# A change to a kernel

A Trainium2 kernel in Tile. Each change is traced through the code before it is run; then its result is given, and at the end why.

## The inputs

From the reference program:

~~~python
D_MODEL = 2048
BATCH = 1
SEQ = 512
DEPTH = 1
CHUNK = 64
D_MIX = D_MODEL
D_HGRN = D_MIX // 2
HGRN_HEAD_DIM = 128
HGRN_HEADS = D_HGRN // HGRN_HEAD_DIM
D_SSM = D_MIX - D_HGRN
SSM_HEAD_DIM = 64
SSM_HEADS = D_SSM // SSM_HEAD_DIM
SSM_GROUPS = 4
SSM_HPG = SSM_HEADS // SSM_GROUPS
SSM_STATE = 128
SSM_CONV = 4
SSM_CONV_DIM = D_SSM + 2 * SSM_GROUPS * SSM_STATE
D_IN_PROJ = 4 * D_HGRN + D_SSM + SSM_CONV_DIM + SSM_HEADS
D_FF = 5632
FFN_CONV = 3
N_MOD = 6
EPS = 1e-6
DT_MIN = 1e-3
DT_MAX = 1e-1
A_MIN = 1.0
A_MAX = 16.0
kernel_name = 'hybrid_hgrn2_ssd_convffn_adaln'
_first_inputs = setup_inputs
_narrow_inputs = setup_inputs
~~~

The reference program's inputs, by name, type and shape:

~~~text
x: float32 [1, 512, 2048]
c: float32 [1, 2048]
w_mod: float32 [1, 2048, 12288]
b_mod: float32 [1, 12288]
norm1_w: float32 [1, 2048]
w_in: float32 [1, 2048, 7184]
hgrn_lb: float32 [2, 1024]
hgrn_gnorm_w: float32 [1, 1024]
ssd_conv_w: float32 [1, 4, 2048]
ssd_conv_b: float32 [1, 2048]
ssd_dt_bias: float32 [1, 16]
ssd_a_log: float32 [1, 16]
ssd_d: float32 [1, 16]
ssd_norm_w: float32 [1, 1024]
w_out: float32 [1, 2048, 2048]
norm2_w: float32 [1, 2048]
ffn_w_up: float32 [1, 2048, 11264]
ffn_conv_w: float32 [1, 3, 11264]
ffn_conv_b: float32 [1, 11264]
ffn_w_down: float32 [1, 5632, 2048]
final_norm_w: float32 [2048]
~~~

## The kernel

This version passes the check below. Parts that the changes do not touch are left out, as marked.

~~~python
from contextlib import ExitStack
import concourse.bass as bass
from concourse import mybir
from concourse._compat import with_exitstack
from concourse.masks import make_identity
F32 = mybir.dt.float32
F32R = mybir.dt.float32r
I8 = mybir.dt.int8
AF = mybir.ActivationFunctionType
ALU = mybir.AluOpType
PSUM = bass.MemoryType.PSUM
P = 128
S = 512
NT = S // P
D = 2048
KT = D // P
DH = 1024
HEADS = 8
GROUPS = 4
HPG = 4
HD = 64
DFF = 5632
NF = DFF // P
EPS = 1e-6
C_Q, C_F, C_V, C_G, C_Z, C_X, C_B, C_C, C_DT = 0, 1024, 2048, 3072, 4096, 5120, 6144, 6656, 7168
SEGMENTS = ((0, 0, 2), (1, 0, 2), (2, 0, 4), (1, 2, 6), (0, 2, 8), (2, 4, 10), (1, 6, 12), (None, 0, 16),
            (2, 10, 16), (0, 8, 16), (1, 12, 16))
LEVELS = (1, 2, 4, 8, 16, 32, 64)
@with_exitstack
def hybrid_block_kernel(
    ctx: ExitStack,
    tc,
    x, c, w_mod, b_mod, norm1_w, w_in, hgrn_lb, hgrn_gnorm_w, ssd_conv_w, ssd_conv_b,
    ssd_dt_bias, ssd_a_log, ssd_d, ssd_norm_w, w_out, norm2_w, ffn_w_up, ffn_conv_w,
    ffn_conv_b, ffn_w_down, final_norm_w, out,
):
    nc = tc.nc
    xd = x.rearrange("b s d -> (b s) d")
    outd = out.rearrange("b s d -> (b s) d")
    wmod, win, wout, wup, wdn = w_mod[0], w_in[0], w_out[0], ffn_w_up[0], ffn_w_down[0]
    cst = ctx.enter_context(tc.tile_pool(name="cst", bufs=1))
    big = ctx.enter_context(tc.tile_pool(name="big", bufs=15))
    wst = ctx.enter_context(tc.tile_pool(name="wst", bufs=5))
    modp = ctx.enter_context(tc.tile_pool(name="modp", bufs=2))
    tmp = ctx.enter_context(tc.tile_pool(name="tmp", bufs=9))
    sml = ctx.enter_context(tc.tile_pool(name="sml", bufs=3))
    psa = ctx.enter_context(tc.tile_pool(name="psa", bufs=6, space=PSUM))
    psm = ctx.enter_context(tc.tile_pool(name="psm", bufs=2, space=PSUM))
    uid = [0]
    def nm(s):
        uid[0] += 1
        return f"{s}_{uid[0]}"
    def E(dtype=F32, name="e", tag="e"):
        return big.tile([P, 2048], dtype, tag=tag, name=nm(name), bufs={"e": 13, "y": 2, "a": 2}[tag])
    def T(name="t", dtype=F32):
        return tmp.tile([P, 512], dtype, tag="t", name=nm(name))
    def ACC(name="acc"):
        return psa.tile([P, 512], F32, tag="acc", name=nm(name))
    def MIS(name="mis"):
        return psm.tile([P, 512], F32, tag="mis", name=nm(name))
    def SM(cols, name="s"):
        return sml.tile([P, cols], F32, tag=f"s{cols}", name=nm(name))
    def CT(shape, name, dtype=F32):
        return cst.tile(shape, dtype, tag=name, name=name)
    V, A, G, PE = nc.vector, nc.scalar, nc.gpsimd, nc.tensor
    def bc(ap, shape):
        return ap.unsqueeze(len(ap.shape)).broadcast_to(shape)
    ident = CT([P, P], "ident")
    make_identity(nc, ident)
    ones = CT([P, P], "ones")
    V.memset(ones, 1.0)
    tri = CT([P, P], "tri")
    G.affine_select(out=tri, in_=ones, pattern=[[1, P]], base=0, channel_multiplier=-1,
                    compare_op=ALU.is_ge, fill=0.0)
    tri64 = CT([P, P], "tri64")
    V.tensor_copy(out=tri64, in_=tri)
    V.memset(tri64[0:64, 64:128], 0.0)
    suf = CT([P, P], "suf")
# ... lines 79 to 82 left out
    V.tensor_copy(out=l1m[0:64, 0:64], in_=suf[0:64, 0:64])
    V.tensor_scalar(out=l1m[64:128, 64:128], in0=tri[64:128, 64:128], scalar1=-1.0, scalar2=None, op0=ALU.mult)
    expo = CT([P, 32], "expo")
    V.memset(expo, -0.5)
    def vec_rows(parts, name, q=nc.gpsimd):
        rows = T(name + "r")
        r = 0
        for ap, k in parts:
            q.dma_start(out=rows[r:r + k, 0:P], in_=ap)
            r += k
        return rows, r, name
    def vec_t(rows, n, name):
        ps = MIS()
        PE.transpose(out=ps[:, 0:n], in_=rows[0:n, 0:P], identity=ident[0:n, 0:n])
        t = CT([P, n], name)
        V.tensor_copy(out=t, in_=ps[:, 0:n])
        return t
    def r1(ap):
        return ap.rearrange("o (r p) -> (o r) p", p=P)
    def r2(ap):
        return ap.rearrange("o w (r p) -> (o w r) p", p=P)
    rows_c = vec_rows([(r1(c), KT)], "cT", nc.sync)
    cT = vec_t(*rows_c)
    csig = SM(KT)
    A.activation(out=csig, in_=cT, func=AF.Sigmoid)
    V.tensor_tensor(out=cT, in0=cT, in1=csig, op=ALU.mult)
    def wchunk(dram, k0, nk, pieces):
        raw = wst.tile([P, 2, 512], F32, tag="raw", name=nm("raw"))
        hi = wst.tile([P, 2, 512], F32R, tag="hi", name=nm("whi"), bufs=2)
        lo = wst.tile([P, 2, 512], F32R, tag="lo", name=nm("wlo"), bufs=2)
        o = w = 0
        parts = []
        for c0, n in pieces:
            nc.sync.dma_start(
                out=raw[:, 0:nk, o:o + n],
                in_=dram[k0 * P:(k0 + nk) * P, c0:c0 + n].rearrange("(k p) n -> p k n", p=P))
            if n < P:
                shp = [P, nk, HD // n, n]
                parts.append((hi[:, 0:nk, o:o + HD].rearrange("p k (r n) -> p k r n", n=n),
                              hi[:, 0:nk, o + HD:o + P].rearrange("p k (r n) -> p k r n", n=n),
                              raw[:, 0:nk, o:o + n].unsqueeze(2).broadcast_to(shp)))
            else:
                w = o + n
            o += n
        if w:
            parts.insert(0, (hi[:, 0:nk, 0:w], lo[:, 0:nk, 0:w], raw[:, 0:nk, 0:w]))
        with tc.high_priority(offset=600):
            for h_, l_, r_ in parts:
                A.copy(out=h_, in_=r_)
                V.tensor_tensor(out=l_, in0=r_, in1=h_.bitcast(F32), op=ALU.subtract)
        return hi, lo
    def mm3(ps, lh, ll, rh, rl, first, last):
        PE.matmul(out=ps, lhsT=lh, rhs=rh, start=first, stop=False)
        PE.matmul(out=ps, lhsT=lh, rhs=rl, start=False, stop=False)
        PE.matmul(out=ps, lhsT=ll, rhs=rh, start=False, stop=last)
    modT = CT([P, 64], "modT")
    MCOL = {0: 0, 1: 16, 3: 32, 4: 48}
    def mod_unit(part, j4):
        acc = modp.tile([P, 512], F32, tag="macc", name=nm("macc"))
        c0 = part * D + j4 * 512
        for q in range(8):
            m = wst.tile([P, 2, 512], F32, tag="raw", name=nm("m"))
            nc.sync.dma_start(out=m, in_=wmod[q * 256:(q + 1) * 256, c0:c0 + 512].rearrange("(k p) n -> p k n", p=P))
            for k in range(2):
                kt = 2 * q + k
                if kt == 0:
                    V.tensor_scalar(out=acc, in0=m[:, k, :], scalar1=cT[:, kt:kt + 1], scalar2=None, op0=ALU.mult)
                else:
                    V.scalar_tensor_tensor(out=acc, in0=m[:, k, :], scalar=cT[:, kt:kt + 1], in1=acc,
                                           op0=ALU.mult, op1=ALU.add)
            if q < 7:
                yield
        ps = MIS()
        if part in (2, 5):
            PE.matmul(out=ps, lhsT=ones, rhs=acc, start=True, stop=True)
            g = gates[part][:, j4 * 512:(j4 + 1) * 512]
            V.tensor_tensor(out=g, in0=g, in1=ps, op=ALU.add)
        else:
            for i in range(4):
                PE.matmul(out=ps[:, i:i + 1], lhsT=acc[:, i * P:(i + 1) * P], rhs=ones[:, 0:1], start=True, stop=True)
            k = 4 * j4
            o = MCOL[part] + k
            V.tensor_tensor(out=modT[:, o:o + 4], in0=ps[:, 0:4], in1=bT[:, part * 16 + k:part * 16 + k + 4],
                            op=ALU.add)
            if part == 4:
                V.scalar_tensor_tensor(out=modT[:, o:o + 4], in0=modT[:, o:o + 4], scalar=1.0, in1=n2T[:, k:k + 4],
                                       op0=ALU.add, op1=ALU.mult)
        yield
    bg = []
    rate, credit = [0], [0]
    def tick(n=None):
        credit[0] += rate[0] if n is None else n
        while credit[0] >= 1:
            credit[0] -= 1
            while bg:
                if next(bg[0], "end") == "end":
                    bg.pop(0)
                else:
                    break
    def mod_pair(j2):
        acc = modp.tile([P, 512], F32, tag="macc", name=nm("macc"))
        for q in range(8):
            m = wst.tile([P, 2, 512], F32, tag="raw", name=nm("m"))
# ... lines 186 to 208 left out
    gates = {}
    def gate_tile(part):
        g = E(name="gate", tag="a")
        nc.scalar.dma_start(out=g, in_=b_mod[0, part * D:(part + 1) * D].partition_broadcast(P))
        gates[part] = g
    def rstd_of(ssq, n, width):
        ms = SM(n, "ms")
        V.tensor_scalar(out=ms, in0=ssq, scalar1=1.0 / width, scalar2=EPS, op0=ALU.mult, op1=ALU.add)
        r = SM(n, "rstd")
        G.tensor_tensor(out=r, in0=ms, in1=expo[:, 0:n], op=ALU.pow)
        return r
    def rstd_bcast(rs):
        ps = MIS()
        for t in range(NT):
            PE.matmul(out=ps[:, t * P:(t + 1) * P], lhsT=rs[:, t:t + 1].broadcast_to([P, P]), rhs=ident,
                      start=True, stop=True)
        return ps
    def transposed_one(src, dst, k0, t, evac, ps, n=4):
        for j in range(n):
            PE.transpose(out=ps[:, j * P:(j + 1) * P], in_=src[:, (k0 + j) * P:(k0 + j + 1) * P], identity=ident)
        o = dst.rearrange("p (j s) -> p j s", j=4)[:, k0 % 4:k0 % 4 + n, t * P:(t + 1) * P]
        i = ps[:, 0:n * P].rearrange("p (j s) -> p j s", j=n)
        if evac % 2:
            A.copy(out=o, in_=i)
        else:
            V.tensor_copy(out=o, in_=i)
    def modulate(src, kt, rb, a, sh, hi, lo):
        t = T("hm")
        V.scalar_tensor_tensor(out=t, in0=src, scalar=a, in1=rb, op0=ALU.mult, op1=ALU.mult)
        A.activation(out=hi, in_=t, func=AF.Identity, bias=sh)
        V.scalar_tensor_tensor(out=lo, in0=t, scalar=sh, in1=hi.bitcast(F32), op0=ALU.add, op1=ALU.subtract)
    xs_ = [E(name="x") for _ in range(NT)]
    xT = [E(name="xT", tag="a" if q == 3 else "e") for q in range(4)]
    def x_load(t):
        nc.sync.dma_start(out=xs_[t], in_=xd[t * P:(t + 1) * P, :])
    xr = {}
    def x_rstd(t):
        ssq = SM(1, "ssq")
        A.activation(out=xbc[t].rearrange("p b s -> p (b s)"), in_=xs_[t], func=AF.Square, accum_out=ssq)
        ms = SM(1, "ms")
        xr[t] = r = SM(1, "rstd")
        A.activation(out=ms, in_=ssq, func=AF.Copy, scale=1.0 / D, bias=EPS)
        G.tensor_tensor(out=r, in0=ms, in1=expo[:, 0:1], op=ALU.pow)
    def x_norm(t):
        A.activation(out=xs_[t], in_=xs_[t], func=AF.Copy, scale=xr[t])
        for q in range(4):
            transposed_one(xs_[t], xT[q], 4 * q, t, q < 3, ACC())
# ... lines 256 to 258 left out
    def h_slot(kt):
        q, j = divmod(kt, 4)
        if j == 0:
            htiles[q] = (E(F32R, "hhi"), E(F32R, "hlo"))
        hi, lo = htiles[q]
        hhi[kt], hlo[kt] = hi[:, j * 512:(j + 1) * 512], lo[:, j * 512:(j + 1) * 512]
    def make_h1(kt):
        h_slot(kt)
        src = xT[kt // 4][:, (kt % 4) * 512:(kt % 4 + 1) * 512]
        t = T("hm")
        A.activation(out=t, in_=src, func=AF.Identity, scale=modT[:, 16 + kt:17 + kt], bias=modT[:, kt:kt + 1])
        A.copy(out=hhi[kt], in_=t)
        V.tensor_tensor(out=hlo[kt], in0=t, in1=hhi[kt].bitcast(F32), op=ALU.subtract)
    def make_h2(kt, src, rb):
        h_slot(kt)
        modulate(src, kt, rb, modT[:, 48 + kt:49 + kt], modT[:, 32 + kt:33 + kt], hhi[kt], hlo[kt])
    ytile = []
    def yv(t):
        return ytile[t // 2].rearrange("p (t f) -> p t f", t=2)[:, t % 2, :]
    xbc = {}
    def ssd_block(ps, g, which):
        ch = {0: 2 * g, 1: 2 * g + 1, 2: 8 + g, 3: 12 + g}[which]
        y = T("cy")
        A.activation(out=y, in_=ps, func=AF.Identity, scale=cwT[:, 48 + ch:49 + ch], bias=cbT[:, ch:ch + 1])
        for k in (1, 2, 3):
            V.scalar_tensor_tensor(out=y[:, k:], in0=ps[:, :S - k], scalar=cwT[:, (3 - k) * 16 + ch:(3 - k) * 16 + ch + 1],
                                   in1=y[:, k:], op0=ALU.mult, op1=ALU.add)
        A.activation(out=xbc[g][:, which, :], in_=y, func=AF.Silu)
    drm = ctx.enter_context(tc.tile_pool(name="drm", bufs=1, space=bass.MemoryType.DRAM))
    acrow = drm.tile([64, P], F32, tag="acrow", name="acrow")
# ... lines 289 to 291 left out
    e3 = CT([P, 3, 64], "e3")
    def ssd_dt(src):
        pt = MIS()
        for t in range(NT):
            PE.transpose(out=pt[:, t * P:(t + 1) * P], in_=src[:, t * P:(t + 1) * P], identity=ident)
        xb, e, z, z2, p = (T(s_)[:, 0:64] for s_ in ("xb", "en", "zz", "z2", "pp"))
        def c4(t_):
            return t_.rearrange("p (c h) -> p c h", c=4)
        V.tensor_tensor(out=c4(xb), in0=c4(pt)[:, :, 0:16], in1=dtb.unsqueeze(1).broadcast_to([P, 4, 16]), op=ALU.add)
        V.tensor_tensor(out=c4(xb), in0=c4(pt)[:, :, 64:80], in1=c4(xb), op=ALU.add)
        V.scalar_tensor_tensor(out=e, in0=xb, scalar=-1.0, in1=xb, op0=ALU.mult, op1=ALU.min)
        A.activation(out=e, in_=e, func=AF.Exp)
        V.tensor_scalar(out=z, in0=e, scalar1=2.0, scalar2=None, op0=ALU.add)
        V.reciprocal(out=z, in_=z)
        V.tensor_tensor(out=z, in0=z, in1=e, op=ALU.mult)
        V.tensor_tensor(out=z2, in0=z, in1=z, op=ALU.mult)
        V.tensor_scalar(out=p, in0=z2, scalar1=1.0 / 19, scalar2=None, op0=ALU.mult)
        for k in (17, 15, 13, 11, 9, 7, 5, 3):
            V.scalar_tensor_tensor(out=p, in0=p, scalar=1.0 / k, in1=z2, op0=ALU.add, op1=ALU.mult)
        V.scalar_tensor_tensor(out=p, in0=p, scalar=1.0, in1=z, op0=ALU.add, op1=ALU.mult)
        V.tensor_scalar(out=xb, in0=xb, scalar1=0.0, scalar2=None, op0=ALU.max)
        V.scalar_tensor_tensor(out=dtt, in0=p, scalar=2.0, in1=xb, op0=ALU.mult, op1=ALU.add)
        V.tensor_tensor(out=c4(dta), in0=c4(dtt), in1=an.unsqueeze(1).broadcast_to([P, 4, 16]), op=ALU.mult)
        pc = MIS()
        for i, m in enumerate((tri, suf, ones, tri64, l1m)):
            PE.matmul(out=pc[:, i * 64:(i + 1) * 64], lhsT=m, rhs=dta, start=True, stop=True)
        A.activation(out=e3.rearrange("p a b -> p (a b)"), in_=pc[:, 0:192], func=AF.Exp)
        V.tensor_scalar(out=negb[:, :, :, 0].rearrange("p h c -> p c h"),
                        in0=pc[:, 192:256].rearrange("p (c h) -> p c h", h=16),
                        scalar1=-1.0, scalar2=None, op0=ALU.mult)
        V.tensor_copy(out=negb[:, :, :, 1].rearrange("p h c -> p c h"),
                      in_=pc[:, 256:320].rearrange("p (c h) -> p c h", h=16))
        pr = MIS()
        PE.matmul(out=pr[0:64, 0:P], lhsT=dta, rhs=tri64, start=True, stop=True)
        ar = T("acr")
        V.tensor_copy(out=ar[0:64, 0:P], in_=pr[0:64, 0:P])
        nc.gpsimd.dma_start(out=acrow, in_=ar[0:64, 0:P])
    def ssd_mix(g):
# ... lines 330 to 333 left out
        dt3 = dtt.rearrange("p (c h) -> p c h", h=16)
        hs = slice(4 * g, 4 * g + 4)
        if not ytile:
            ytile.extend([E(name="y", tag="y"), E(name="y", tag="y")])
        ea = E(name="xdt", tag="a")
        xdt = ea[:, 0:1024].rearrange("p (c f) -> p c f", c=4)
        xdec = ea[:, 1024:2048].rearrange("p (c f) -> p c f", c=4)
        def ycols(cp):
            return ytile[cp].rearrange("p (t f) -> p t f", t=2)[:, :, g * 256:(g + 1) * 256]
        def h4(ap):
            return ap.rearrange("p c (h f) -> p c h f", h=4)
        ps = MIS()
        for t in range(NT):
            PE.matmul(out=ps[:, t * P:(t + 1) * P], lhsT=xb[:, 2, t * P:(t + 1) * P],
                      rhs=xb[:, 3, t * P:(t + 1) * P], start=True, stop=True)
            yield 0
        cbm = T("cbm")
        V.tensor_tensor(out=cbm.rearrange("p (c t) -> p c t", c=4), in0=ps.rearrange("p (c t) -> p c t", c=4),
                        in1=tri.unsqueeze(1).broadcast_to([P, 4, P]), op=ALU.mult)
        mt = {}
        def decay(h):
            hh = 4 * g + h
            m = mt[h] = T("mm")
            nc.gpsimd.dma_start(out=m.rearrange("p (c t) -> p c t", c=4),
                                in_=acrow.rearrange("(c h) t -> h c t", h=16)[hh].partition_broadcast(P))
            m8 = m.rearrange("p (a t) -> p a t", a=8)
            V.tensor_tensor(out=m8, in0=m8, in1=bc(negb[:, hh, :, :].rearrange("p c b -> p (c b)"), [P, 8, 64]),
                            op=ALU.add)
            V.tensor_scalar(out=m, in0=m, scalar1=0.0, scalar2=None, op0=ALU.min)
            A.activation(out=m, in_=m, func=AF.Exp)
            V.tensor_tensor(out=m, in0=m, in1=cbm, op=ALU.mult)
        decay(0)
        for cp in range(2):
            ps = MIS()
            for cc in range(2):
                for b in range(2):
                    t = 2 * cp + cc
                    PE.transpose(out=ps[:, cc * 256 + b * P:cc * 256 + (b + 1) * P], in_=xb[:, b, t * P:(t + 1) * P],
                                 identity=ident)
                    yield 0
            xv = ps.rearrange("p (c h f) -> p c h f", c=2, h=4)
            shp = [P, 2, 4, HD]
            c2 = slice(2 * cp, 2 * cp + 2)
            V.tensor_tensor(out=h4(xdt[:, c2, :]), in0=xv, in1=bc(dt3[:, c2, hs], shp), op=ALU.mult)
            V.tensor_tensor(out=h4(ycols(cp)), in0=xv,
                            in1=bc(dskip[:, hs].unsqueeze(1).broadcast_to([P, 2, 4]), shp), op=ALU.mult)
            V.tensor_tensor(out=h4(xdec[:, c2, :]), in0=h4(xdt[:, c2, :]), in1=bc(dec[:, c2, hs], shp), op=ALU.mult)
        bt = xb[:, 2, :].rearrange("p (c n) -> p c n", c=4)
        ps = MIS()
        for t in range(NT):
            PE.transpose(out=ps[:, t * P:(t + 1) * P], in_=xb[:, 2, t * P:(t + 1) * P], identity=ident)
            yield 0
        A.copy(out=bt, in_=ps.rearrange("p (c f) -> p c f", c=4))
        yield 3
        hst = []
        pst = None
        for cch in range(3):
            if cch % 2 == 0:
                pst = MIS()
            pc = pst[:, (cch % 2) * 256:(cch % 2 + 1) * 256]
            PE.matmul(out=pc, lhsT=bt[:, cch, :], rhs=xdec[:, cch, :], start=True, stop=True)
            yield 0
            hn = xb[:, cch // 2, (cch % 2) * 256:(cch % 2 + 1) * 256]
            if cch == 0:
                V.tensor_copy(out=hn, in_=pc)
            else:
                V.tensor_tensor(out=hn.rearrange("p (h f) -> p h f", h=4), in0=hst[-1].rearrange("p (h f) -> p h f", h=4),
                                in1=bc(cdb[:, cch, hs], [P, 4, HD]), op=ALU.mult)
                V.tensor_tensor(out=hn, in0=hn, in1=pc, op=ALU.add)
            hst.append(hn)
        for h in range(4):
            if h < 3:
                decay(h + 1)
            ps = MIS()
            for cch in range(4):
                PE.matmul(out=ps[:, cch * HD:(cch + 1) * HD], lhsT=mt[h][:, cch * P:(cch + 1) * P],
                          rhs=xdt[:, cch, h * HD:(h + 1) * HD], start=True, stop=True)
                yield 0
            for cp in range(2):
                yh = ycols(cp)[:, :, h * HD:(h + 1) * HD]
                V.tensor_tensor(out=yh, in0=yh, in1=ps[:, cp * 128:(cp + 1) * 128].rearrange("p (t f) -> p t f", t=2),
                                op=ALU.add)
            if h < 3:
                ps = MIS()
                cch = h + 1
                PE.matmul(out=ps[:, 0:256], lhsT=xb[:, 3, cch * P:(cch + 1) * P], rhs=hst[h], start=True, stop=True)
                t = T("yo")[:, 0:256]
                V.tensor_tensor(out=t.rearrange("p (h f) -> p h f", h=4),
                                in0=ps[:, 0:256].rearrange("p (h f) -> p h f", h=4),
                                in1=bc(eac[:, cch, hs], [P, 4, HD]), op=ALU.mult)
                yo = yv(cch)[:, g * 256:(g + 1) * 256]
                V.tensor_tensor(out=yo, in0=yo, in1=t, op=ALU.add)
                yield 0
    otile = []
    vtiles = {}
    orstd = CT([P, 8, 4], "orstd")
    def ov(t):
        return otile[t // 2].rearrange("p (t f) -> p t f", t=2)[:, t % 2, :]
    def hgrn_f(ps, h, f, k):
        A.activation(out=f, in_=ps, func=AF.Sigmoid)
        V.tensor_scalar(out=f, in0=f, scalar1=omlT[:, h:h + 1], scalar2=lbT[:, h:h + 1], op0=ALU.mult, op1=ALU.add)
        A.activation(out=k, in_=ps, func=AF.Sigmoid, scale=-1.0)
        V.tensor_scalar(out=k, in0=k, scalar1=omlT[:, h:h + 1], scalar2=None, op0=ALU.mult)
    def hgrn_q(ps):
        q = T("q")
        A.activation(out=q, in_=ps, func=AF.Sigmoid)
        V.tensor_tensor(out=q, in0=q, in1=ps, op=ALU.mult)
        return q
    def hgrn_mix(h, f, k, q):
        vt = vtiles[h // 4].rearrange("p (c n) -> p c n", c=4)[:, :, (h % 4) * P:(h % 4 + 1) * P]
        ps = MIS()
        for cch in range(4):
            sl = slice(cch * P, (cch + 1) * P)
            PE.matmul(out=ps[:, sl], lhsT=k[:, sl], rhs=q[:, sl], start=True, stop=True)
            yield 0
        att = T("att")
        V.tensor_tensor(out=att.rearrange("p (c t) -> p c t", c=4), in0=ps.rearrange("p (c t) -> p c t", c=4),
                        in1=ident.unsqueeze(1).broadcast_to([P, 4, P]), op=ALU.mult)
        V.tensor_tensor(out=q, in0=q, in1=f, op=ALU.mult)
        yield 2
        tcur = f
        for lv in LEVELS:
            nb = S // (2 * lv)
            ps = MIS()
            npc = P // (2 * lv)
            qv = q.rearrange("p (b two j) -> p b two j", two=2, j=lv)
            kv = k.rearrange("p (b two j) -> p b two j", two=2, j=lv)
            for cch in range(4):
                PE.matmul(out=ps[:, cch * 64:(cch + 1) * 64], lhsT=k[:, cch * P:(cch + 1) * P],
                          rhs=qv[:, cch * npc:(cch + 1) * npc, 1, :], start=True, stop=True)
                if cch < 3:
                    yield 0
            tv = tcur.rearrange("p (b two) -> p b two", two=2)
            V.tensor_tensor(out=qv[:, :, 1, :], in0=qv[:, :, 1, :], in1=bc(tv[:, :, 0], [P, nb, lv]), op=ALU.mult)
# ... lines 468 to 472 left out
            tcur = tv[:, :, 0]
            yield 2
        kt_ = T("Kt")[:, 0:3 * P]
        ps = MIS()
        for cch in range(3):
            PE.transpose(out=ps[:, cch * P:(cch + 1) * P], in_=k[:, cch * P:(cch + 1) * P], identity=ident)
            yield 0
        A.copy(out=kt_, in_=ps[:, 0:3 * P])
        yield 1
        ps = MIS()
        for cch in range(3):
            sl = slice(cch * P, (cch + 1) * P)
            PE.matmul(out=ps[:, sl], lhsT=kt_[:, sl], rhs=vt[:, cch, :], start=True, stop=True)
            yield 0
        st = T("st")
        V.tensor_copy(out=st[:, 0:P], in_=ps[:, 0:P])
        for cch in (1, 2):
            V.scalar_tensor_tensor(out=st[:, cch * P:(cch + 1) * P], in0=st[:, (cch - 1) * P:cch * P],
                                   scalar=tcur[:, cch:cch + 1], in1=ps[:, cch * P:(cch + 1) * P],
                                   op0=ALU.mult, op1=ALU.add)
        po = MIS()
        for cch in range(4):
            sl = slice(cch * P, (cch + 1) * P)
            PE.matmul(out=po[:, sl], lhsT=att[:, sl], rhs=vt[:, cch, :], start=True, stop=(cch == 0))
            yield 0
            if cch > 0:
                PE.matmul(out=po[:, sl], lhsT=q[:, sl], rhs=st[:, (cch - 1) * P:cch * P], start=False, stop=True)
                yield 0
        if not otile:
            otile.extend([E(name="o"), E(name="o")])
        for cp in range(2):
            A.copy(out=otile[cp].rearrange("p (t f) -> p t f", t=2)[:, :, h * P:(h + 1) * P],
                   in_=po[:, cp * 256:(cp + 1) * 256].rearrange("p (t f) -> p t f", t=2))
        sq = SM(4, "osq")
        for cch in range(4):
            junk = SM(P, "junk")
            A.activation(out=junk, in_=ov(cch)[:, h * P:(h + 1) * P], func=AF.Square, accum_out=sq[:, cch:cch + 1])
        r = rstd_of(sq, 4, P)
        V.tensor_copy(out=orstd[:, h, :], in_=r)
    active, waiting = [], []
    def small(n=1):
        for g_ in active:
            g_[1] -= 1
        for _ in range(n):
            while len(active) < 2 and waiting:
                active.append([waiting.pop(0), 0])
            for g_ in active:
                if g_[1] <= 0:
                    active.remove(g_)
                    w = next(g_[0], None)
                    if w is not None:
                        g_[1] = w
                        active.append(g_)
                    break
    def drain():
        while active or waiting:
            small()
    def feat_group(pieces, blocks, chunk_src=win, kts=range(0, KT, 2), accs=None, span=(0, KT)):
        accs = accs or [ACC() for _ in blocks]
        for k0 in kts:
            hi, lo = wchunk(chunk_src, k0, 2, pieces)
            tick()
            for kk in range(2):
                kt = k0 + kk
                for a_, b_ in zip(accs, blocks):
                    lh, ll = hi[:, kk, b_], lo[:, kk, b_]
                    if pieces[0][1] < P:
                        PE.matmul(out=a_, lhsT=lh, rhs=hhi[kt], start=kt == span[0], stop=False)
                        PE.matmul(out=a_, lhsT=lh, rhs=hlo[kt], start=False, stop=kt == span[1] - 1)
                    else:
                        mm3(a_, lh, ll, hhi[kt], hlo[kt], kt == span[0], kt == span[1] - 1)
                    small()
        return accs
    def tok_group(dram, c0, lhi, llo, order, w=512, before=None):
        accs = [ACC()[:, 0:w] for _ in range(NT)]
        n = len(order)
        for i in range(0, n, 2):
            if before:
                before(order[i])
            hi, lo = wchunk(dram, order[i], 2, [(c0, w)])
            tick()
            for kk in range(2):
                kt = order[i] + kk
                for t in range(NT):
                    ts = slice(t * P, (t + 1) * P)
                    mm3(accs[t], lhi[kt][:, ts], llo[kt][:, ts], hi[:, kk, 0:w], lo[:, kk, 0:w],
                        i + kk == 0, i + kk == n - 1)
                    small()
        return accs
    def bl(i):
        return slice(i * P, (i + 1) * P)
    lmask = {}
    def level_masks():
        one8 = tmp.tile([P, 256], I8, tag="t", name="one8")
        V.memset(one8, 1)
        for h in LEVELS:
            nb = P // (2 * h)
            m = CT([P, 256], f"lm{h}", I8)
            G.affine_select(out=m, in_=one8, pattern=[[0, 4], [-2 * h, nb], [0, h]], base=0,
                            channel_multiplier=1, compare_op=ALU.is_ge, fill=0.0)
            G.affine_select(out=m, in_=m, pattern=[[0, 4], [2 * h, nb], [0, h]], base=h - 1,
                            channel_multiplier=-1, compare_op=ALU.is_ge, fill=0.0)
            lmask[h] = m
    sets = {
        0: [([(C_X, 256), (C_B, P), (C_C, P)], [(0, 0), (0, 1), (0, 2), (0, 3)]),
            ([(C_X + 256, 256)], [(1, 0), (1, 1)])],
        1: [([(C_X + 512, 256), (C_B + 2 * P, P), (C_C + 2 * P, P)], [(2, 0), (2, 1), (2, 2), (2, 3)]),
            ([(C_B + P, P), (C_C + P, P)], [(1, 2), (1, 3)])],
        2: [([(C_X + 768, 256), (C_B + 3 * P, P), (C_C + 3 * P, P)], [(3, 0), (3, 1), (3, 2), (3, 3)]),
            ([(C_DT, 16)], [None])],
    }
    for g in range(4):
# ... lines 585 to 588 left out
    def advance(p, q=8):
        while steps and steps[0] <= (p, q):
            next(gens[steps.pop(0)[0]], None)
    for t in range(NT):
        x_load(t)
    rows_1 = vec_rows([(r1(b_mod), 96), (r1(norm1_w), 16), (r1(norm2_w), 16)], "p1", nc.sync)
    for t in range(NT):
        x_rstd(t)
        x_norm(t)
# ... lines 598 to 606 left out
    def v_group(grp):
        accs = tok_group(win, C_V + 512 * grp, hhi, hlo, list(range(KT)), before=lambda kt: advance(*divmod(9 + 2 * kt + 45, 9)) if not grp else None)
        vt = E(name="v")
        vtiles[grp] = vt
        for t in range(NT):
            A.copy(out=vt[:, t * 512:(t + 1) * 512], in_=accs[t])
    for st, k0, k1 in SEGMENTS:
        if k0 == 2 and st == 1:
            p2 = vec_t(*rows_2)
            gnT, snT, cwT, cbT = p2[:, 0:8], p2[:, 8:16], p2[:, 16:80], p2[:, 80:96]
            lb0, lb1 = p2[:, 96:104], p2[:, 104:112]
            lmx = SM(8)
            V.tensor_tensor(out=lmx, in0=lb0, in1=lb1, op=ALU.max)
            lbT, omlT = CT([P, 8], "lbT"), CT([P, 8], "omlT")
            le0, le1 = SM(8), SM(8)
            V.tensor_tensor(out=le0, in0=lb0, in1=lmx, op=ALU.subtract)
            V.tensor_tensor(out=le1, in0=lb1, in1=lmx, op=ALU.subtract)
            A.activation(out=le0, in_=le0, func=AF.Exp)
            A.activation(out=le1, in_=le1, func=AF.Exp)
            V.tensor_tensor(out=le1, in0=le1, in1=le0, op=ALU.add)
            V.reciprocal(out=le1, in_=le1)
            V.tensor_tensor(out=lbT, in0=le0, in1=le1, op=ALU.mult)
            V.tensor_scalar(out=omlT, in0=lbT, scalar1=-1.0, scalar2=1.0, op0=ALU.mult, op1=ALU.add)
            rows_h = T("ph")[:, 0:48]
            for i, ap in enumerate((ssd_dt_bias, ssd_a_log, ssd_d)):
                nc.gpsimd.dma_start(out=rows_h[:, 16 * i:16 * i + 16], in_=ap[0].partition_broadcast(P))
            dtb, an, dskip = (CT([P, 16], s_) for s_ in ("dtb", "an", "dskip"))
            V.tensor_copy(out=dtb, in_=rows_h[:, 0:16])
            V.tensor_copy(out=dskip, in_=rows_h[:, 32:48])
            A.activation(out=an, in_=rows_h[:, 16:32], func=AF.Exp)
            V.tensor_scalar(out=an, in0=an, scalar1=-1.0, scalar2=None, op0=ALU.mult)
        if st is None:
            v_group(0)
            continue
        accs = [[ACC() for _ in b] for _, b in sets[st]]
        for ka in range(k0, k1, 2):
            advance(ka // 2)
            for (pieces, blocks), ac in zip(sets[st], accs):
                feat_group(pieces, [bl(i) for i in range(len(blocks))], kts=[ka], accs=ac, span=(k0, k1))
            n_piece += 1
            tgt = n_piece * 7 // 2
            advance(*divmod(9 + tgt, 9))
        for (_, blocks), ac in zip(sets[st], accs):
            for b_, a_ in zip(blocks, ac):
                src, d_ = (a_, dtraw) if b_ is None else (a_, xbc[b_[0]][:, b_[1], :])
                if st not in seen:
                    A.copy(out=d_, in_=src)
                else:
                    V.tensor_tensor(out=d_, in0=d_, in1=src, op=ALU.add)
                if k1 == KT and b_ is not None:
                    ssd_block(d_, *b_)
        if k1 == KT and st == 2:
            ssd_dt(dtraw)
        seen.add(st)
    for g in (0, 3, 2, 1):
        waiting.append(ssd_mix(g))
    v_group(1)
    bg.extend(mod_unit(4, j) for j in range(4))
    for pr in range(4):
        h0 = 2 * pr
        rate[0] = 0.5
        accs = feat_group([(C_F + P * h0, 256), (C_Q + P * h0, 256)], [bl(i) for i in range(4)])
        fkt = E(name="FK", tag="a").rearrange("p (a s) -> p a s", a=4)
        for i in range(2):
            f_, k_ = fkt[:, 2 * i, :], fkt[:, 2 * i + 1, :]
            hgrn_f(accs[i], h0 + i, f_, k_)
            waiting.append(hgrn_mix(h0 + i, f_, k_, hgrn_q(accs[2 + i])))
    gate_tile(2)
    bg.extend([mod_unit(2, j) for j in range(4)] + [mod_unit(3, j) for j in range(4)])
    rate[0] = 1.5
    for j in range(2):
        accs = tok_group(win, C_Z + 512 * j, hhi, hlo, list(range(KT)))
        ysq = SM(8, "ysq")
        for t in range(NT):
            sg = T("zs")
            A.activation(out=sg, in_=accs[t], func=AF.Silu)
            yo = yv(t)[:, j * 512:(j + 1) * 512]
            V.tensor_tensor(out=yo, in0=yo, in1=sg, op=ALU.mult)
            for i in range(2):
                A.activation(out=sg[:, 0:256], in_=yo[:, i * 256:(i + 1) * 256], func=AF.Square,
                             accum_out=ysq[:, 2 * t + i:2 * t + i + 1])
        r = rstd_of(ysq, 8, 256)
        for t in range(NT):
            yo = yv(t)[:, j * 512:(j + 1) * 512]
            for i in range(2):
                V.tensor_scalar(out=yo[:, i * 256:(i + 1) * 256], in0=yo[:, i * 256:(i + 1) * 256],
                                scalar1=r[:, 2 * t + i:2 * t + i + 1], scalar2=None, op0=ALU.mult)
    mhi, mlo = [None] * KT, [None] * KT
    mt_ = {}
    def make_mix(kt):
        q, j = divmod(kt, 4)
        if q not in mt_:
            mt_[q] = (E(F32R, "mhi"), E(F32R, "mlo"))
        hi, lo = mt_[q][0][:, j * 512:(j + 1) * 512], mt_[q][1][:, j * 512:(j + 1) * 512]
        mhi[kt], mlo[kt] = hi, lo
        src, col, w = (ov, kt, gnT[:, kt:kt + 1]) if kt < 8 else (yv, kt - 8, snT[:, kt - 8:kt - 7])
        ps = MIS()
        for t in range(NT):
            PE.transpose(out=ps[:, t * P:(t + 1) * P], in_=src(t)[:, col * P:(col + 1) * P], identity=ident)
        A.activation(out=hi, in_=ps, func=AF.Copy, scale=w)
        V.scalar_tensor_tensor(out=lo, in0=ps, scalar=w, in1=hi.bitcast(F32), op0=ALU.mult, op1=ALU.subtract)
    for j in range(2):
        accs = tok_group(win, C_G + 512 * j, hhi, hlo, list(range(KT)))
        if j:
            drain()
        for kt in range(8 + 4 * j, 12 + 4 * j):
            make_mix(kt)
        for t in range(NT):
            sg = T("gs")
            A.activation(out=sg, in_=accs[t], func=AF.Silu)
            for i in range(4):
                h = 4 * j + i
                o = ov(t)[:, h * P:(h + 1) * P]
                V.scalar_tensor_tensor(out=o, in0=o, scalar=orstd[:, h, t:t + 1], in1=sg[:, i * P:(i + 1) * P],
                                       op0=ALU.mult, op1=ALU.mult)
    order = list(range(8, 16)) + list(range(0, 8))
    for kt in range(8):
        make_mix(kt)
    x1 = []
    for t in range(NT):
        x1t = E(name="x1")
        nc.sync.dma_start(out=x1t, in_=xd[t * P:(t + 1) * P, :])
        x1.append(x1t)
    x1T = []
    ssq2 = CT([P, 4, 5], "ssq2")
    for q in range(4):
        x1T.append(E(name="x1T", tag=("y", "y", "a", "e")[q]))
    for n, (c0, w) in enumerate(((0, 512), (512, 512), (1024, 512), (1536, 256), (1792, 256))):
        accs = tok_group(wout, c0, mhi, mlo, order, w)
        cs = slice(c0, c0 + w)
        with tc.high_priority(offset=2000 if n == 4 else 0):
            for t in range(NT):
                m = T("g1")[:, 0:w]
                V.tensor_tensor(out=m, in0=accs[t], in1=gates[2][:, cs], op=ALU.mult)
                V.tensor_tensor(out=x1[t][:, cs], in0=x1[t][:, cs], in1=m, op=ALU.add)
                A.activation(out=m, in_=x1[t][:, cs], func=AF.Square, accum_out=ssq2[:, t, n:n + 1])
                transposed_one(x1[t], x1T[c0 // 512], c0 // P, t, t if n < 4 else 1, MIS(), w // P)
    tick(99)
    with tc.high_priority(offset=2000):
        ssqs = SM(4, "ssq")
        V.tensor_reduce(out=ssqs, in_=ssq2, op=ALU.add, axis=mybir.AxisListType.X)
        rb = rstd_bcast(rstd_of(ssqs, 4, D))
    for kt in range(KT):
        make_h2(kt, x1T[kt // 4][:, (kt % 4) * 512:(kt % 4 + 1) * 512], rb)
    fcw = CT([P, 3 * 2 * NF], "fcw")
    fcb = CT([P, 2 * NF], "fcb")
    fw = r2(ffn_conv_w)
    for i in range(3):
        rows = T("fr")
        nc.scalar.dma_start(out=rows[0:2 * NF, 0:P], in_=fw[i * 2 * NF:(i + 1) * 2 * NF, :])
        ps = MIS()
        PE.transpose(out=ps[:, 0:2 * NF], in_=rows[0:2 * NF, 0:P], identity=ident[0:2 * NF, 0:2 * NF])
        V.tensor_copy(out=fcw[:, i * 2 * NF:(i + 1) * 2 * NF], in_=ps[:, 0:2 * NF])
    rows = T("fr")
    nc.scalar.dma_start(out=rows[0:2 * NF, 0:P], in_=r1(ffn_conv_b))
    ps = MIS()
    PE.transpose(out=ps[:, 0:2 * NF], in_=rows[0:2 * NF, 0:P], identity=ident[0:2 * NF, 0:2 * NF])
    V.tensor_copy(out=fcb, in_=ps[:, 0:2 * NF])
    gate_tile(5)
    bg.extend(mod_unit(5, j) for j in range(4))
    rate[0] = 1
    ahi, alo = [None] * NF, [None] * NF
    def conv3(ps, ch):
        y = T("fy")
        A.activation(out=y, in_=ps, func=AF.Identity, scale=fcw[:, 4 * NF + ch:4 * NF + ch + 1], bias=fcb[:, ch:ch + 1])
        V.scalar_tensor_tensor(out=y[:, 1:], in0=ps[:, :S - 1], scalar=fcw[:, 2 * NF + ch:2 * NF + ch + 1], in1=y[:, 1:],
                               op0=ALU.mult, op1=ALU.add)
        V.scalar_tensor_tensor(out=y[:, 2:], in0=ps[:, :S - 2], scalar=fcw[:, ch:ch + 1], in1=y[:, 2:],
                               op0=ALU.mult, op1=ALU.add)
        return y
    def up(u):
        f0 = 2 * u
        accs = feat_group([(f0 * P, 256), (DFF + f0 * P, 256)], [bl(0), bl(2), bl(1), bl(3)], chunk_src=wup)
        unit = E(F32R, "act", tag=("y", "y", "a")[u % 3])
        for i in range(2):
            f = f0 + i
            yg = conv3(accs[2 * i], f)
            yv_ = conv3(accs[2 * i + 1], NF + f)
            A.activation(out=yg, in_=yg, func=AF.Silu)
            V.tensor_tensor(out=yg, in0=yg, in1=yv_, op=ALU.mult)
            ahi[f], alo[f] = unit[:, i * 512:(i + 1) * 512], unit[:, 1024 + i * 512:1024 + (i + 1) * 512]
            A.copy(out=ahi[f], in_=yg)
            V.tensor_tensor(out=alo[f], in0=yg, in1=ahi[f].bitcast(F32), op=ALU.subtract)
    def down(p):
        for q in range(4):
            accs = tok_group(wdn, q * 512, ahi, alo, list(range(4 * p, 4 * p + 4)))
            cs = slice(q * 512, (q + 1) * 512)
            for t in range(NT):
                m = T("g2")
                V.tensor_tensor(out=m, in0=accs[t], in1=gates[5][:, cs], op=ALU.mult)
                V.tensor_tensor(out=x1[t][:, cs], in0=x1[t][:, cs], in1=m, op=ALU.add)
    def down_last(p):
        whi, wlo = [], []
        for q in range(4):
            whi.append(E(F32R, "dhi").rearrange("p (k n) -> p k n", k=4))
            wlo.append(E(F32R, "dlo").rearrange("p (k n) -> p k n", k=4))
            for h in range(2):
                raw = wst.tile([P, 2, 512], F32, tag="raw", name=nm("raw"))
                k0 = 4 * p + 2 * h
                nc.sync.dma_start(out=raw, in_=wdn[k0 * P:(k0 + 2) * P, q * 512:(q + 1) * 512].rearrange(
                    "(k p) n -> p k n", p=P))
                hs = slice(2 * h, 2 * h + 2)
                A.copy(out=whi[q][:, hs, :], in_=raw)
                V.tensor_tensor(out=wlo[q][:, hs, :], in0=raw, in1=whi[q][:, hs, :].bitcast(F32), op=ALU.subtract)
        cuts = ((0, 512), (512, 512), (1024, 512), (1536, 256), (1792, 256))
        for t in range(NT):
            ts = slice(t * P, (t + 1) * P)
            sq = SM(5, "fsq")
            for n, (c0, w) in enumerate(cuts):
                acc = ACC()[:, 0:w]
                q, o = divmod(c0, 512)
                for k in range(4):
                    f = 4 * p + k
                    mm3(acc, ahi[f][:, ts], alo[f][:, ts], whi[q][:, k, o:o + w], wlo[q][:, k, o:o + w], k == 0, k == 3)
                cs = slice(c0, c0 + w)
                m = T("g2")[:, 0:w]
                V.tensor_tensor(out=m, in0=acc, in1=gates[5][:, cs], op=ALU.mult)
                V.tensor_tensor(out=x1[t][:, cs], in0=x1[t][:, cs], in1=m, op=ALU.add)
                A.activation(out=m, in_=x1[t][:, cs], func=AF.Square, accum_out=sq[:, n:n + 1])
# ... lines 826 to 841 left out
    NP = NF // 4
# ... lines 843 to 852 left out
_INS = ['x', 'c', 'w_mod', 'b_mod', 'norm1_w', 'w_in', 'hgrn_lb', 'hgrn_gnorm_w', 'ssd_conv_w', 'ssd_conv_b',
        'ssd_dt_bias', 'ssd_a_log', 'ssd_d', 'ssd_norm_w', 'w_out', 'norm2_w', 'ffn_w_up', 'ffn_conv_w',
        'ffn_conv_b', 'ffn_w_down', 'final_norm_w']
_OUTS = [((1, 512, 2048), 'float32')]
def kernel(**inputs):
# ... lines 858 to 863 left out
    for name in _INS:
        a = _np.ascontiguousarray(inputs[name])
        arrays[f"in_{name}_dram"] = a
        args.append(nc.dram_tensor(f"in_{name}_dram", a.shape, mybir.dt.from_np(a.dtype), kind="ExternalInput").ap())
    for i, (shape, dtype) in enumerate(_OUTS):
        import numpy as np
        args.append(nc.dram_tensor(f"out_{i}_dram", shape, mybir.dt.from_np(np.dtype(dtype)), kind="ExternalOutput").ap())
# ... lines 871 to 875 left out
~~~

## The check

Each version is built for the chip and then run in the instruction-level simulator with its race detector on. The run must end, and the outputs must be finite and agree with the reference within bounds. A version can fail by a data race, a semaphore race, a deadlock, NaN or inf, wrong values, a read of memory that it has not written, or a refusal by the build. The simulator fills memory that was never written with NaN and refuses most reads of bytes that still belong to an earlier tile. Tile gives a tile its slot at its first write; tiles of one tag take their slots in the order in which the code first writes them, while other ready work may be reordered; a deadlock over slots is found when the kernel is built. The race detector takes semaphore waits and drains, with what follows from them, as order. Queue order serves between TensorE's matmuls and transposes, except in the row-tile case below; on another engine it does not order a compute instruction's write after an earlier compute instruction's read, whatever the distance. It also counts as data races, when nothing orders them, two engines on one PSUM bank and 32-partition quadrant, reads included; two matmuls from different row tiles of one tiling mode into one bank and quadrant; and two Pool instructions in which different Q7 cores both read or both write the same 16 partitions, the cores being counted from each operand's start partition. A wait on an engine's compute instruction covers its earlier compute instructions. Most reads of SBUF or PSUM bytes last written under another tensor's name are refused, padding included.

## Change 1, to the kernel above

~~~diff
--- before.py
+++ after.py
@@ -44,8 +44,9 @@
     modp = ctx.enter_context(tc.tile_pool(name="modp", bufs=2))
     tmp = ctx.enter_context(tc.tile_pool(name="tmp", bufs=9))
     sml = ctx.enter_context(tc.tile_pool(name="sml", bufs=3))
-    psa = ctx.enter_context(tc.tile_pool(name="psa", bufs=6, space=PSUM))
+    psa = ctx.enter_context(tc.tile_pool(name="psa", bufs=5, space=PSUM))
     psm = ctx.enter_context(tc.tile_pool(name="psm", bufs=2, space=PSUM))
+    psx = ctx.enter_context(tc.tile_pool(name="psx", bufs=1, space=PSUM))
     uid = [0]
     def nm(s):
         uid[0] += 1
@@ -54,9 +55,16 @@
         return big.tile([P, 2048], dtype, tag=tag, name=nm(name), bufs={"e": 13, "y": 2, "a": 2}[tag])
     def T(name="t", dtype=F32):
         return tmp.tile([P, 512], dtype, tag="t", name=nm(name))
-    def ACC(name="acc"):
+    third = [0]
+    def ACC(name="acc", sixth=False):
+        if sixth:
+            return psx.tile([P, 512], F32, tag="six", name=nm(name))
         return psa.tile([P, 512], F32, tag="acc", name=nm(name))
     def MIS(name="mis"):
+        if third[0]:
+            third[0] = third[0] % 3 + 1
+            if third[0] == 1:
+                return psx.tile([P, 512], F32, tag="six", name=nm(name))
         return psm.tile([P, 512], F32, tag="mis", name=nm(name))
     def SM(cols, name="s"):
         return sml.tile([P, cols], F32, tag=f"s{cols}", name=nm(name))
@@ -409,6 +417,7 @@
                 PE.matmul(out=ps[:, cch * HD:(cch + 1) * HD], lhsT=mt[h][:, cch * P:(cch + 1) * P],
                           rhs=xdt[:, cch, h * HD:(h + 1) * HD], start=True, stop=True)
                 yield 0
+            yield 3
             for cp in range(2):
                 yh = ycols(cp)[:, :, h * HD:(h + 1) * HD]
                 V.tensor_tensor(out=yh, in0=yh, in1=ps[:, cp * 128:(cp + 1) * 128].rearrange("p (t f) -> p t f", t=2),
@@ -424,7 +433,7 @@
                 yo = yv(cch)[:, g * 256:(g + 1) * 256]
                 V.tensor_tensor(out=yo, in0=yo, in1=t, op=ALU.add)
                 yield 0
-    otile = []
+    otile, heads = [], []
     vtiles = {}
     orstd = CT([P, 8, 4], "orstd")
     def ov(t):
@@ -509,6 +518,7 @@
             A.activation(out=junk, in_=ov(cch)[:, h * P:(h + 1) * P], func=AF.Square, accum_out=sq[:, cch:cch + 1])
         r = rstd_of(sq, 4, P)
         V.tensor_copy(out=orstd[:, h, :], in_=r)
+        heads.append(h)
     active, waiting = [], []
     def small(n=1):
         for g_ in active:
@@ -532,9 +542,9 @@
         for k0 in kts:
             hi, lo = wchunk(chunk_src, k0, 2, pieces)
             tick()
-            for kk in range(2):
-                kt = k0 + kk
-                for a_, b_ in zip(accs, blocks):
+            for a_, b_ in zip(accs, blocks):
+                for kk in range(2):
+                    kt = k0 + kk
                     lh, ll = hi[:, kk, b_], lo[:, kk, b_]
                     if pieces[0][1] < P:
                         PE.matmul(out=a_, lhsT=lh, rhs=hhi[kt], start=kt == span[0], stop=False)
@@ -551,10 +561,10 @@
                 before(order[i])
             hi, lo = wchunk(dram, order[i], 2, [(c0, w)])
             tick()
-            for kk in range(2):
-                kt = order[i] + kk
-                for t in range(NT):
-                    ts = slice(t * P, (t + 1) * P)
+            for t in range(NT):
+                ts = slice(t * P, (t + 1) * P)
+                for kk in range(2):
+                    kt = order[i] + kk
                     mm3(accs[t], lhi[kt][:, ts], llo[kt][:, ts], hi[:, kk, 0:w], lo[:, kk, 0:w],
                         i + kk == 0, i + kk == n - 1)
                     small()
@@ -638,7 +648,7 @@
         if st is None:
             v_group(0)
             continue
-        accs = [[ACC() for _ in b] for _, b in sets[st]]
+        accs = [[ACC(sixth=(st < 2 and (i, j) == (1, 1))) for j in range(len(b))] for i, (_, b) in enumerate(sets[st])]
         for ka in range(k0, k1, 2):
             advance(ka // 2)
             for (pieces, blocks), ac in zip(sets[st], accs):
@@ -658,6 +668,7 @@
         if k1 == KT and st == 2:
             ssd_dt(dtraw)
         seen.add(st)
+    third[0] = 1
     for g in (0, 3, 2, 1):
         waiting.append(ssd_mix(g))
     v_group(1)
@@ -671,10 +682,33 @@
             f_, k_ = fkt[:, 2 * i, :], fkt[:, 2 * i + 1, :]
             hgrn_f(accs[i], h0 + i, f_, k_)
             waiting.append(hgrn_mix(h0 + i, f_, k_, hgrn_q(accs[2 + i])))
-    gate_tile(2)
-    bg.extend([mod_unit(2, j) for j in range(4)] + [mod_unit(3, j) for j in range(4)])
+    mhi, mlo = [None] * KT, [None] * KT
+    mt_ = {}
+    def make_mix(kt):
+        while len(heads) < 8:
+            yield 1
+        q, j = divmod(kt, 4)
+        if q not in mt_:
+            mt_[q] = (E(F32R, "mhi"), E(F32R, "mlo"))
+        hi, lo = mt_[q][0][:, j * 512:(j + 1) * 512], mt_[q][1][:, j * 512:(j + 1) * 512]
+        mhi[kt], mlo[kt] = hi, lo
+        src, col, w = (ov, kt, gnT[:, kt:kt + 1]) if kt < 8 else (yv, kt - 8, snT[:, kt - 8:kt - 7])
+        ps = MIS()
+        for t in range(NT):
+            PE.transpose(out=ps[:, t * P:(t + 1) * P], in_=src(t)[:, col * P:(col + 1) * P], identity=ident)
+            yield 0
+        A.activation(out=hi, in_=ps, func=AF.Copy, scale=w)
+        V.scalar_tensor_tensor(out=lo, in0=ps, scalar=w, in1=hi.bitcast(F32), op0=ALU.mult, op1=ALU.subtract)
+        made.add(kt)
+    made = set()
+    def need_mix(kt):
+        while not {kt, kt + 1} <= made:
+            small()
+    bg.extend(mod_unit(p_, j) for p_, j in ((3, 0), (3, 1), (2, 0), (2, 1), (2, 2), (2, 3), (3, 2), (3, 3)))
     rate[0] = 1.5
     for j in range(2):
+        if j:
+            gate_tile(2)
         accs = tok_group(win, C_Z + 512 * j, hhi, hlo, list(range(KT)))
         ysq = SM(8, "ysq")
         for t in range(NT):
@@ -691,26 +725,12 @@
             for i in range(2):
                 V.tensor_scalar(out=yo[:, i * 256:(i + 1) * 256], in0=yo[:, i * 256:(i + 1) * 256],
                                 scalar1=r[:, 2 * t + i:2 * t + i + 1], scalar2=None, op0=ALU.mult)
-    mhi, mlo = [None] * KT, [None] * KT
-    mt_ = {}
-    def make_mix(kt):
-        q, j = divmod(kt, 4)
-        if q not in mt_:
-            mt_[q] = (E(F32R, "mhi"), E(F32R, "mlo"))
-        hi, lo = mt_[q][0][:, j * 512:(j + 1) * 512], mt_[q][1][:, j * 512:(j + 1) * 512]
-        mhi[kt], mlo[kt] = hi, lo
-        src, col, w = (ov, kt, gnT[:, kt:kt + 1]) if kt < 8 else (yv, kt - 8, snT[:, kt - 8:kt - 7])
-        ps = MIS()
-        for t in range(NT):
-            PE.transpose(out=ps[:, t * P:(t + 1) * P], in_=src(t)[:, col * P:(col + 1) * P], identity=ident)
-        A.activation(out=hi, in_=ps, func=AF.Copy, scale=w)
-        V.scalar_tensor_tensor(out=lo, in0=ps, scalar=w, in1=hi.bitcast(F32), op0=ALU.mult, op1=ALU.subtract)
+        if j == 0:
+            waiting.extend(make_mix(kt) for kt in range(8, 12))
     for j in range(2):
         accs = tok_group(win, C_G + 512 * j, hhi, hlo, list(range(KT)))
         if j:
             drain()
-        for kt in range(8 + 4 * j, 12 + 4 * j):
-            make_mix(kt)
         for t in range(NT):
             sg = T("gs")
             A.activation(out=sg, in_=accs[t], func=AF.Silu)
@@ -719,20 +739,21 @@
                 o = ov(t)[:, h * P:(h + 1) * P]
                 V.scalar_tensor_tensor(out=o, in0=o, scalar=orstd[:, h, t:t + 1], in1=sg[:, i * P:(i + 1) * P],
                                        op0=ALU.mult, op1=ALU.mult)
+    waiting.extend(make_mix(kt) for kt in list(range(12, 16)) + list(range(0, 8)))
     order = list(range(8, 16)) + list(range(0, 8))
-    for kt in range(8):
-        make_mix(kt)
-    x1 = []
-    for t in range(NT):
-        x1t = E(name="x1")
-        nc.sync.dma_start(out=x1t, in_=xd[t * P:(t + 1) * P, :])
-        x1.append(x1t)
-    x1T = []
+    x1, x1T = [], []
     ssq2 = CT([P, 4, 5], "ssq2")
-    for q in range(4):
-        x1T.append(E(name="x1T", tag=("y", "y", "a", "e")[q]))
+    def before_out(kt):
+        need_mix(kt)
+        if len(made) == KT and not x1:
+            for t in range(NT):
+                x1t = E(name="x1")
+                nc.sync.dma_start(out=x1t, in_=xd[t * P:(t + 1) * P, :])
+                x1.append(x1t)
     for n, (c0, w) in enumerate(((0, 512), (512, 512), (1024, 512), (1536, 256), (1792, 256))):
-        accs = tok_group(wout, c0, mhi, mlo, order, w)
+        accs = tok_group(wout, c0, mhi, mlo, order, w, before=before_out)
+        if n == 0:
+            x1T.extend(E(name="x1T", tag=("y", "y", "a", "e")[q]) for q in range(4))
         cs = slice(c0, c0 + w)
         with tc.high_priority(offset=2000 if n == 4 else 0):
             for t in range(NT):
~~~

### Trace

1. Hunks in order.
- Pools: `psa` 6→5, `psm` 2, new `psx` 1, all PSUM.
- `ACC(sixth=True)` takes tag `six`; `MIS()` takes `six` every third call once `third[0]` is nonzero.
- `ssd_mix`: `yield 3` between the four matmuls into `ps` and the adds that read it.
- `heads` list, appended at the end of `hgrn_mix`.
- `feat_group` and `tok_group`: `kk` becomes the inner loop.
- Segment accumulators: block (1,1) of sets 0 and 1 uses `six`.
- `third[0] = 1` after the segments.
- `make_mix` becomes a generator with a gate on `heads`; `made` and `need_mix` are new; the order in `bg` changes; `gate_tile(2)` moves to the second C_Z pass.
- Mixes 8..11 are queued after the first C_Z pass, the others after C_G; `x1` is loaded in `before_out`, and `x1T` is made after the first output group's matmuls.

2. PSUM space. 5 + 2 + 1 = 8 tiles of 2 KiB, eight banks exactly. Sets 0 and 1 have 4 + 2 blocks, so 5 `acc` and 1 `six`; set 2 has 4 + 1, so 5 `acc`. The token groups and later feature groups take 4. No group wants a sixth `acc`.

3. Is `six` used by both sides at once? `MIS` skips the branch while `third[0]` is 0, and it becomes 1 only after the last segment. From there 1→2 gives `mis`, 2→3 gives `mis`, 3→1 gives `six`. The earlier sixth accumulators are read by `A.copy` or the `V` add, and the tile release orders the next owner after those.

4. Accumulation after the loop swap. In `feat_group`, block a runs kk=0 then 1; `start` is `kt == span[0]`, met first at kk=0, and `stop` at `span[1]-1`, last at kk=1. For span (2,6): start at kt 2, then 3, 4, stop at 5. In `tok_group`, `i + kk == 0` is each accumulator's first product and `n - 1` its last. Each accumulator owns its bank, so a `first_mm` clears no other group's bits; the Trainium skill's PSUM page gives the clear as bank by quadrant.

5. Can the fixed rotation deadlock? If generator A holds `six` and B makes three more `MIS` calls, B waits for A. That is fatal if A's release needs a `T` tile ordered behind a `T` of B that depends on B's `six`. Holds ending in a `T` (`cbm`, `att`, `kt_`, `st`) last three or four steps of A. B's densest run is `pst`, `pst`, `ps` for h=0: three calls in four steps, but its third is first read only after four matmuls and the pause. The one place that allocates and writes a `T` in one step is `yo`, whose previous `MIS` is the preceding `ps`, several steps back. The long holds (`ps` with `yield 3`, `po` with seven matmuls) end in a `V` add and an `A.copy`, with no `T`. A's later matmuls stay schedulable while B's wait. No cycle is found on the printed lines; the left-out lines in the level loop and at the head of `ssd_mix` are not judged.

6. Does the pause move `ssd_mix` past its readers? Yields per generator: 4 + 8 + 4 + 1 + 3 + 16 + 3 + 4 new = 43, so 44 steps. Two in lockstep lose about one call per shared pause: about 93 calls a pair, 187 for all four. The first C_Z epilogue comes after 64 + 256 + 64 = 384 calls, so every `ytile` contribution is emitted before `yo * sg`.

7. Slot chains behind these counts. `fkt` (tag `a`, 2) for pair 0 needs `xdt` of group 2 released; its accumulators block pair 1, whose `q` tiles are first written after call 192. Group 2's last `T` (`yo`, h=2) falls near call 170, before them. `vt` of group 1 may need an `xbc` tile freed by the first pair of mixes, near 93, ahead of the `q` tiles at 128.
A head takes 5 + 28 + 4 + 3 + 7 + 1 = 48 steps, so heads 0,1 end near 283 and 2,3 near 379. Pair 3's `fkt` waits for heads 2,3, and the C_Z accumulators wait for pair 3's. The first `zs` tile comes after call 384; the last `st` of head 3 near 364. The order holds with about 20 calls to spare.

8. `T` occupancy near call 350: q2..q7 = 6, `att` 2, `kt_` 1, nine in all. The next `kt_` waits for the first one's matmuls, then `st` follows; none of these releases depends on a later-ordered `T` tile. It is tight but acyclic.

9. Reads of `o` and `orstd`. C_G pass 0 is scaled after call 512, past heads 0..3. Pass 1 calls `drain()` first. Should `make_mix` have to wait, it yields 1, is moved to the end of `active`, and the remaining head takes the alternate calls, so `heads` reaches 8 and the loop ends.

10. Early mixes 8..11 read `yv` columns 0..511. `waiting.extend(make_mix(kt) for kt in range(8, 12))` stands after the first C_Z epilogue, which normalises exactly those. Mixes 12..15 and 0..7 are queued after the second pass and after all `o` scaling. The generator expression binds each `kt` as the argument.

11. SBUF `e` slots: `hhi`/`hlo` 8, `v` 2, `o` 2 = 12 of 13. The gate on eight heads means both `v` tiles have had their last read, so `mhi`/`mlo` for q=2 fit. After C_G the eight h tiles go. Finally 8 mix + 4 `x1` + 1 `x1T` = 13, with the `o` tiles past their last read once all mixes are made.

12. `need_mix`: the order begins at 8, made by the drain; at 12 it steps `small()` until {12,13} are made; the generators are queued and nothing else gates them. At kt=6 `made` reaches 16 and `x1` is loaded, before the n=0 epilogue uses `x1[t]`. `x1T` is extended before `transposed_one`. `mhi[kt]` is set and written in code before its matmul.

13. Does `mod_unit(2, …)` reach `gates[2]` before it exists or is filled? Units take 8 steps. `rate` 0.5 over 32 ticks gives 16 of the 32 steps of part 4; the first C_Z pass gives 12 more, still part 4. `gate_tile(2)` runs before the second pass; (2,0) finishes at total step 56 and (2,1) at 64, where C_G ends. (2,2) and (2,3) end 8 and 16 steps into the output groups, ahead of n=2 and n=3, and (3,3) at 32, before `make_h2`. The gate DMA needs a slot of tag `a`, freed by heads 4,5 near 475, before the first add.

14. Operands: transposes still write fp32 PSUM from SBUF, `A` and `V` read a single PSUM operand, and Pool gets no PSUM tile. No new row tile or shared bank appears.

15. Weighing. No certain fault turned up. The riskiest change is the `six` slot held across `yield 3` and through `po`; it likely closes, since those holds end in `V.tensor_tensor(out=yh, …)` and `A.copy(out=otile…)`, which need no `T`. Next is the margin of step 7. The forecast is a pass, with a slot deadlock at build as the main alternative.

Verdict before the run: it passes the check (chance of passing: 80 in 100).

### Result

The version passed the check. It also gave the right result on a Trainium2 chip.

## Why change 1 passed

A near version deadlocked:

~~~text
DeadlockException: Deadlock detected!
Tile mlo_1101_6770 (needed by I-6803, InstTensorScalarPtr from kernel.py::701) is waiting for a slot of tag 'e' of pool 'big' (bufs=13); all of that tag's slots are held by mhi_1036_6423, mhi_1063_6523, mhi_1078_6637, mhi_1100_6769, mlo_1037_6424, mlo_1064_6524, mlo_1079_6638, o_685_4277, o_686_4278, x1_1046_6492, x1_1047_6494, x1_1048_6496, x1_1049_6498.
Tile mis_1109_6824 (needed by I-6825, InstMatmult from kernel.py::698) is waiting for a slot of tag 'six' of pool 'psx' (bufs=1); all of that tag's slots are held by mis_1102_6771.
[cut]
~~~

From that version to this one:

~~~diff
--- before.py
+++ after.py
@@ -742,15 +742,17 @@
     waiting.extend(make_mix(kt) for kt in list(range(12, 16)) + list(range(0, 8)))
     order = list(range(8, 16)) + list(range(0, 8))
-    x1 = []
-    for t in range(NT):
-        x1t = E(name="x1")
-        nc.sync.dma_start(out=x1t, in_=xd[t * P:(t + 1) * P, :])
-        x1.append(x1t)
-    x1T = []
+    x1, x1T = [], []
     ssq2 = CT([P, 4, 5], "ssq2")
-    for q in range(4):
-        x1T.append(E(name="x1T", tag=("y", "y", "a", "e")[q]))
+    def before_out(kt):
+        need_mix(kt)
+        if len(made) == KT and not x1:
+            for t in range(NT):
+                x1t = E(name="x1")
+                nc.sync.dma_start(out=x1t, in_=xd[t * P:(t + 1) * P, :])
+                x1.append(x1t)
     for n, (c0, w) in enumerate(((0, 512), (512, 512), (1024, 512), (1536, 256), (1792, 256))):
-        accs = tok_group(wout, c0, mhi, mlo, order, w, before=need_mix)
+        accs = tok_group(wout, c0, mhi, mlo, order, w, before=before_out)
+        if n == 0:
+            x1T.extend(E(name="x1T", tag=("y", "y", "a", "e")[q]) for q in range(4))
         cs = slice(c0, c0 + w)
         with tc.high_priority(offset=2000 if n == 4 else 0):
~~~

The tightest place is tag `e` of `big`, 13 slots, at the hand-over from mixes to output groups. Two `o` tiles stay live until mixes 0 to 7 have transposed them, and the `x1` tiles stay live through the last output group. The rule comes from the settled Tile behaviour and the message: slots go in first-write order, and a tile waits until a holder is released.

In the near version the four `x1` DMAs stood before the output loop. The mixes had become generators stepped inside `tok_group`, so most of their tiles were first written after `x1`. The message lists the holders: 4 `mhi`, 3 `mlo`, 2 `o`, 4 `x1`, which is 13, with `mlo_1101_6770` waiting. No `o` can go before the last mixes run, and no `x1` before the output accumulators finish, which need those mixes. The wait of `mis_1109_6824` on `six` is likely a consequence: its holder `mis_1102_6771` cannot be released while the `mlo` write is blocked.

Here `if len(made) == KT and not x1:` puts the `x1` writes after every mix in code order. The slots then hold 8 mix + 4 `x1` + 1 `x1T` = 13, with both `o` tiles releasable. On the chip the version gave the right result.

The trace in hindsight. Steps 11 and 12 decided it: 8 + 4 + 1 = 13, and `x1` is written only once `made` is complete. The near version lacks exactly that order.

Step 12 is false in "at 12 it steps `small()` until {12,13} are made". A mix takes 5 steps, so {12,13} need 10 calls, and the pieces for 8 and 10 already give 16. Stepping first happens at kt=4 (48 calls against 50), then at 6 (58 against 60). Its load of `x1` at 6 stands.

Step 5 is false in "The one place that allocates and writes a `T` in one step is `yo`": `cbm`, `att` and `st` are also allocated and written in one step. On the printed lines, `yo` is the one `T` written from a `MIS` tile taken in that same step.

Steps 5 to 8 rest partly on left-out lines of `hgrn_mix` and `ssd_mix`, and the head length of 48 assumes no yield there. The pass settles their doubt about `six` and the `T` margin for this schedule only.

To carry over. When tile writers become generators stepped inside a later loop, recount the tag's slots in the new first-write order, and check that no long-lived tile is written ahead of tiles whose readers must release the remaining slots.
